# A change to a kernel

A Trainium2 kernel in Tile. Each change is traced through the code before it is run; then its result is given, and at the end why.

## The inputs

From the reference program:

~~~python
D_MODEL = 1024
BATCH = 1
SEQ = 1024
DEPTH = 1
DEC_BATCH = 1
DEC_SEQ = 64
PAST_LEN = 512
CHUNK = 64
RET_HEADS = 4
RET_DK = 128
RET_DV = 128
GLA_HEADS = 4
GLA_DK = 64
GLA_DV = 128
GLA_RANK = 16
GLA_TAU = 16.0
D_FF = 2816
CONV_W = 3
ROPE_BASE = 10000.0
EPS = 1e-6
RET_W = RET_HEADS * RET_DV
GLA_W = GLA_HEADS * GLA_DV
MIX_W = RET_W + GLA_W
IN_WIDTHS = (RET_HEADS * RET_DK, RET_HEADS * RET_DK, RET_W, RET_W,
             GLA_HEADS * GLA_DK, GLA_HEADS * GLA_DK, GLA_W, GLA_W, GLA_RANK)
D_IN = sum(IN_WIDTHS)
kernel_name = "hybrid_retention_gla_convffn_stream_step"
_drawn_inputs = setup_inputs
def setup_inputs(seed: int = 0) -> dict:
    key = jax.random.key(seed)
    ks = jax.random.split(key, 24)
    n = jax.random.normal
    f = jnp.float32
    return {
        "x_prompt": n(ks[0], (BATCH, SEQ, D_MODEL), f),
        "x_sample": n(ks[1], (DEC_BATCH, DEC_SEQ, D_MODEL), f),
        "c_prompt": n(ks[2], (BATCH, D_MODEL), f),
        "c_sample": n(ks[3], (DEC_BATCH, D_MODEL), f),
        "state_ret": 0.5 * n(ks[4], (DEPTH, DEC_BATCH, RET_HEADS, RET_DK, RET_DV), f),
        "state_gla": 0.5 * n(ks[5], (DEPTH, DEC_BATCH, GLA_HEADS, GLA_DK, GLA_DV), f),
        "cache_ffn_conv": n(ks[6], (DEPTH, DEC_BATCH, CONV_W - 1, D_FF), f),
        "w_ada": 0.3 * D_MODEL ** -0.5 * n(ks[7], (DEPTH, D_MODEL, 6 * D_MODEL), f),
        "b_ada": 0.02 * n(ks[8], (DEPTH, 6 * D_MODEL), f),
        "g_norm_mix": 1.0 + 0.05 * n(ks[9], (DEPTH, D_MODEL), f),
        "w_in": D_MODEL ** -0.5 * n(ks[10], (DEPTH, D_MODEL, D_IN), f),
        "w_a2": GLA_RANK ** -0.5 * n(ks[11], (DEPTH, GLA_RANK, GLA_HEADS * GLA_DK), f),
        "b_a2": 0.1 * n(ks[12], (DEPTH, GLA_HEADS * GLA_DK), f),
        "g_ret_norm": 1.0 + 0.05 * n(ks[13], (DEPTH, RET_W), f),
        "g_gla_norm": 1.0 + 0.05 * n(ks[14], (DEPTH, GLA_W), f),
        "w_out": MIX_W ** -0.5 * n(ks[15], (DEPTH, MIX_W, D_MODEL), f),
        "g_norm_ffn": 1.0 + 0.05 * n(ks[16], (DEPTH, D_MODEL), f),
        "w_ffn_in": D_MODEL ** -0.5 * n(ks[17], (DEPTH, D_MODEL, 2 * D_FF), f),
        "conv_w": 0.5 * n(ks[18], (DEPTH, CONV_W, D_FF), f),
        "conv_b": 0.02 * n(ks[19], (DEPTH, D_FF), f),
        "w_ffn_out": D_FF ** -0.5 * n(ks[20], (DEPTH, D_FF, D_MODEL), f),
        "g_final": 1.0 + 0.05 * n(ks[21], (D_MODEL,), f),
    }
def setup_inputs(seed=0):
    import zlib
    import numpy as np
    out = dict(_drawn_inputs(seed))
    spreads = {}
    factors = {'state_gla': 5.733,
     'cache_ffn_conv': 5.81,
     'g_ret_norm': 8.0,
     'g_gla_norm': 8.0,
     'conv_b': 34.574}
    for name, (base, spread) in spreads.items():
        noise = np.random.default_rng([zlib.crc32(name.encode()), seed]).standard_normal(out[name].shape)
        drawn = base * np.exp(spread * noise) if base else spread * noise
        out[name] = __import__('jax').numpy.asarray(drawn.astype(out[name].dtype))
    for name, factor in factors.items():
        out[name] = (out[name] * factor).astype(out[name].dtype)
    return out
~~~

## The kernel

This version passes the check below. Parts that the changes do not touch are left out, as marked.

~~~python
from contextlib import ExitStack
from functools import partial
from types import SimpleNamespace
import numpy as np
import concourse.bass as bass
import concourse.tile as tile
from concourse import mybir
from concourse.masks import make_identity
from concourse._compat import with_exitstack
F32 = mybir.dt.float32
F32R = mybir.dt.float32r
I32 = mybir.dt.int32
AF = mybir.ActivationFunctionType
ALU = mybir.AluOpType
PSUM = bass.MemoryType.PSUM
P = 128
# ... lines 17 to 20 left out
CW = 384
# ... lines 22 to 39 left out
KK_ON_VECTOR = (1, 3, 5)
# ... lines 41 to 68 left out
        self.flow, self.eng, self.rate, self.fixed = flow, eng, rate, fixed
# ... lines 70 to 82 left out
class Flow:
# ... lines 84 to 87 left out
    def start(self, gen, delay=0.0):
        s = [gen, self.t + delay, False, False]
        self.side.append(s)
# ... lines 91 to 113 left out
class Order:
    def __init__(self, slots, slack):
        self.ops, self.slack = [], slack
        self.bufs, self.got, self.freed = slots, {k: [] for k in slots}, {}
    def op(self, eng, cost, fn, deps=(), get=None, put=(), late=0.15, at=0.0):
        o = SimpleNamespace(eng=eng, cost=cost, fn=fn, deps=list(deps), get=get, put=put,
                            late=late, at=at, rank=0.0, end=None)
        self.ops.append(o)
        return o
    def emit(self):
# ... lines 124 to 142 left out
        while left:
# ... lines 144 to 149 left out
            if o.get:
                self.got[o.get[0]].append(o.get[1])
# ... lines 152 to 163 left out
):
    nc = tc.nc
    ctx.enter_context(tc.manual_schedule())
    flow = Flow()
    T = nc.tensor
    V = Engine(flow, nc.vector, 960.0, 0.08)
    S = Engine(flow, nc.scalar, 1200.0, 0.09)
    G = Engine(flow, nc.gpsimd, 470.0, 0.09)
# ... lines 172 to 181 left out
    def bank(pool=ps_mm, tag="mm"):
# ... lines 183 to 186 left out
    G.memset(ones, 1.0)
    def rows(ap):
        return ap.rearrange("(k p) -> k p", p=P)
    def mm(out, lhsT, rhs, start, stop, more=False):
        T.matmul(out, lhsT, rhs, start=start, stop=stop, skip_group_check=more)
        n = int(np.prod(rhs.shape[1:]))
        flow.t += max(n / 2400 + 0.0025, 0.108) if rhs.dtype == F32R else max(n / 600, 0.213)
    def tr(out, in_, n=P):
        T.transpose(out=out, in_=in_, identity=ident[0:n, 0:n])
        flow.t += 0.11
    def mm3(out, trip, first=True, last=True, tick=True):
        n = len(trip)
        for i, (sh, sl, mh, ml) in enumerate(trip):
            mm(out, sh, mh, first and i == 0, False)
            mm(out, sh, ml, False, False)
            mm(out, sl, mh, False, last and i == n - 1)
# ... lines 203 to 207 left out
    def ring_load(src, nk, ncol):
# ... lines 209 to 211 left out
        ring.append([False])
# ... lines 213 to 219 left out
    def plan(src, nk, ncol):
        units.append((src, nk, ncol))
    def load_unit():
        loaded.append((*ring_load(*units[len(loaded)]), flow.t))
    def split_unit():
# ... lines 225 to 229 left out
        S.copy(out=hi, in_=raw)
# ... lines 231 to 233 left out
        lows.append((low, flow.t + LOW_WAIT))
        split.append((hi, lo))
    def do_lows(force=False):
        while lows and (force or flow.t >= lows[0][1]):
            lows.pop(0)[0]()
# ... lines 239 to 245 left out
    flow.pump = pump
    def take(n=1):
        out = []
        for u in range(done[0], done[0] + n):
# ... lines 250 to 256 left out
            out.append(split[u])
# ... lines 258 to 265 left out
    def rsqrt_steps(v, n, tag, out, w=P):
        ii = smallp[0].tile([P, n], I32, tag=tag + "i", name=tag + "i", bufs=2)[0:w]
        V.tensor_scalar(out=ii, in0=v.bitcast(I32), scalar1=1, scalar2=None,
                        op0=ALU.logical_shift_right)
        yield
        jj = smallp[0].tile([P, n], I32, tag=tag + "j", name=tag + "j", bufs=2)[0:w]
        V.tensor_scalar(out=jj, in0=ii, scalar1=-1, scalar2=0x5F3759DF,
                        op0=ALU.mult, op1=ALU.add)
# ... lines 274 to 285 left out
        out.append(r)
# ... lines 287 to 299 left out
    def load_x(t):
# ... lines 301 to 303 left out
        else:
            G.memset(xt[SMP:P, :], 0.0)
            nc.sync.dma_start(out=xt[0:SMP, :], in_=x_sample[0])
    wt = {}
    def wa_load(which, q, half):
        wa = wt[which, q, half] = headp.tile([P, 4, 256], F32, tag="wa", name="wa", bufs=WA_BUFS)
        c0 = which * D + q * 256
        nc.sync.dma_start(out=wa, in_=w_ada[0, half * 512:half * 512 + 512, c0:c0 + 256]
# ... lines 312 to 316 left out
    at = 0
# ... lines 318 to 329 left out
    T.transpose(out=pv[:, 0:16], in_=cr, identity=ident[0:16, 0:16])
    S.activation(out=csil.rearrange("p k j -> p j k"),
                 in_=pv[:, 0:16].rearrange("p (j k) -> p j k", j=2), func=AF.Silu)
# ... lines 333 to 340 left out
        V.tensor_copy(out=v1, in_=pv[:, 0:NV1])
        V.tensor_scalar(out=bp1, in0=vec("bada", 0, 48), scalar1=1.0, scalar2=None, op0=ALU.add)
        V.tensor_scalar(out=ghalf, in0=vec("ggla", 0, 4), scalar1=0.5, scalar2=None, op0=ALU.mult)
# ... lines 344 to 368 left out
        S.activation(out=junk, in_=xs[c * 3 + j], func=AF.Square, accum_out=ssqs[c][:, j:j + 1])
    def norm_steps(c):
        vv = small.tile([P, 3], F32, tag="vv", name="vv", bufs=3)
        V.tensor_scalar(out=vv, in0=ssqs[c], scalar1=1.0 / D, scalar2=EPS, op0=ALU.mult,
                        op1=ALU.add)
# ... lines 374 to 384 left out
    S.copy(out=c4[:, :, 0:2], in_=csil)
    V.tensor_tensor(out=c4[:, :, 2:4], in0=csil, in1=c4[:, :, 0:2].bitcast(F32), op=ALU.subtract)
    fold = const.tile([4, 2], F32, name="fold")
    V.tensor_tensor(out=fold, in0=ident[0:4, 0:2], in1=ident[0:4, 2:4], op=ALU.add)
    def wa_hi(which, q, half):
        wa = wt[which, q, half]
        hi = headp.tile([P, 4, 256], F32R, tag="whi", name="whi", bufs=WH_BUFS)
        S.copy(out=hi, in_=wa)
        wt[which, q, half] = (hi, wa)
    def wa_lo(which, q, half):
        hi, wa = wt[which, q, half]
        lo = headp.tile([P, 4, 256], F32R, tag="wlo", name="wlo", bufs=WL_BUFS)
        V.tensor_tensor(out=lo, in0=wa, in1=hi.bitcast(F32), op=ALU.subtract)
        wt[which, q, half] = (hi, lo)
    def mod_mm(which, q, half, low):
        if half + low == 0:
            wt[which, q] = bank(ps_o, "o")
        pr = wt[which, q]
        hi, lo = wt[which, q, half]
        for i in range(4):
            kk = half * 4 + i
            if low:
                mm(pr[0:2, 0:256], c4[:, kk, 0:2], lo[:, i, :], False, kk == KD - 1)
            else:
                mm(pr[0:4, 0:256], c4[:, kk, :], hi[:, i, :], kk == 0, False)
    def mod_copy(which, q):
        sr = wt[which, q, "r"] = headp.tile([4, 256], F32, tag="rows", name="rows", bufs=1)
        S.copy(out=sr, in_=wt[which, q][0:4, 0:256])
    def mod_turn(which, q):
        sr = wt[which, q, "r"]
        pm = wt[which, q, "m"] = bank(ps_st, "st")
        for i in range(2):
            mm(pm[:, 2 * i:2 * i + 2], sr[:, i * P:(i + 1) * P], fold, True, True)
# ... lines 418 to 420 left out
    def accumulate(acc, w, kk, j):
        if kk == 0:
            V.tensor_scalar(out=acc, in0=w, scalar1=csil[:, kk, j:j + 1], scalar2=None,
                            op0=ALU.mult)
        else:
            V.scalar_tensor_tensor(out=acc, in0=w, scalar=csil[:, kk, j:j + 1], in1=acc,
                                   op0=ALU.mult, op1=ALU.add)
    def mod_loads(todo, out):
        for which, dst, q in todo:
            for kk in range(0, KD, 2):
                while not ring_free() or len(loaded) <= len(split) or len(out) > 1:
                    yield 0.3
                out.append((*ring_load(w_ada[0, kk * P:(kk + 2) * P, which * D + q * 512:
                                             which * D + q * 512 + 512], 2, 512), flow.t))
                yield 0.3
    def mod_piece(which, dst, q, loads):
        accs = [attn.tile([P, 512], F32, tag=f"acc{j}", name=f"acc{j}", bufs=1) for j in range(2)]
        for kk in range(0, KD, 2):
            while not loads or flow.t < loads[0][2] + 5.0:
                yield 0.3
            raw, used, _ = loads.pop(0)
            for i in range(2):
                for j in range(2):
                    while V.behind() > VECTOR_LIMIT or S.behind() > SCALAR_LIMIT:
                        yield 0.3
                    if j and phase[0] == "ret":
                        if kk + i == 0:
                            S.activation(out=accs[1], in_=raw[:, i, :], func=AF.Copy,
                                         scale=csil[:, 0, 1:2])
                        else:
                            pr = qkp.tile([P, 512], F32, tag="gt", name="prod", bufs=2)
                            S.activation(out=pr, in_=raw[:, i, :], func=AF.Copy,
                                         scale=csil[:, kk + i, 1:2])
                            G.tensor_tensor(out=accs[1], in0=accs[1], in1=pr, op=ALU.add)
                    else:
                        accumulate(accs[j], raw[:, i, :], kk + i, j)
# ... lines 457 to 461 left out
        sums = small.tile([P, 4, 2], F32, tag="msum", name="msum", bufs=2)
# ... lines 463 to 528 left out
        S.copy(out=h[c][k][0], in_=hw[c, k])
# ... lines 530 to 532 left out
    def make_h(c, k):
# ... lines 534 to 536 left out
        h_lo(c, k, G)
# ... lines 538 to 561 left out
    def ev_gla(p, name, scale):
        lst = qk[p, name] = []
        slots = qs if name == "q" else ks
        def f(c, w, ps):
            t = slots.get()
            if w < CW:
                G.memset(t[:, w:CW], 0.0)
            S.mul(out=t[:, 0:w], in_=ps[:, 0:w], mul=scale)
            lst.append(t)
        return f
    def gate_gla(m):
        def f(c, w, ps):
# ... lines 574 to 580 left out
            else:
                V.scalar_tensor_tensor(out=gt[:, 0:w], in0=gt[:, 0:w], scalar=1.0,
                                       in1=ps[:, 0:w], op0=ALU.add, op1=ALU.mult)
                G.tensor_tensor(out=mt[:, 0:w], in0=mt[:, 0:w], in1=gt[:, 0:w], op=ALU.mult)
# ... lines 585 to 595 left out
    def enter_gla():
        head_ctx.close()
        attn = attn_ctx.enter_context(tc.tile_pool(name="attn", bufs=3, reuse_waits="tile"))
        glap = gla_ctx.enter_context(tc.tile_pool(name="glap", bufs=3, reuse_waits="tile"))
        rga = glap.tile([P, KD, 16], F32, tag="rga", name="rga", bufs=1)
        nc.sync.dma_start(out=rga, in_=w_in[0, :, C_GA:C_GA + 16].rearrange("(k p) c -> p k c", p=P))
        wa2 = glap.tile([32, 256], F32, name="wa2", bufs=1)
        for i in range(2):
            nc.sync.dma_start(out=wa2[16 * i:16 * i + 16, :], in_=w_a2[0])
        tmask = glap.tile([P, 128 + 64 * len(LEVELS)], I32, name="tmask", bufs=1)
        nc.sync.dma_start(out=tmask, in_=t_mask)
        wga = glap.tile([P, KD, 32], F32R, tag="wga", name="wga", bufs=1)
        S.copy(out=wga[:, :, 0:16], in_=rga)
        V.tensor_tensor(out=wga[:, :, 16:32], in0=rga, in1=wga[:, :, 0:16].bitcast(F32),
                        op=ALU.subtract)
        return attn, glap, wga, wa2, tmask
# ... lines 612 to 620 left out
    def add_wa(which, q):
        for half in range(2):
            if (which, q) != (SC, 0):
                ld[which, q, half] = op("SP", 1.46, partial(wa_load, which, q, half),
                                         get=("wa", (which, q, half)))
    def add_unit():
# ... lines 627 to 629 left out
        ul[u] = op("Pool", 2.3, lambda: lows.pop(0)[0](G), [uh[u]] + ([ul[u - 1]] if u else []))
    def add_mod(which, q):
        prev = []
        for half in range(2):
            a = (which, q, half)
# ... lines 635 to 638 left out
            for low in range(2):
                prev = [op("PE", 0.44 if q else 0.86, partial(mod_mm, which, q, half, low),
                           [lo if low else hi] + prev, get=("o", (which, q)) if half + low == 0 else None,
# ... lines 642 to 649 left out
    def add_norm(c):
        sq = [op("ACT", 1.04, partial(norm_sum, c, j), [ld["x", c, j]] if c else [], late=DMA_LATE)
              for j in range(3)]
        steps = norm_steps(c)
        prev = sq
        for _ in range(12):
            prev = [op("DVE", 0.07, partial(next, steps, None), prev)]
        scl[c] = [op("DVE", 0.66, partial(norm_scale, c, j, V), prev) for j in range(3)]
    def add_h(c, k):
        t = op("PE", 0.33, partial(h_turn, c, k), scl[c], get=("sc", (c, k)))
        m = ("ACT", 0.56, S) if k % 2 else ("DVE", 0.6, V)
        a = op(*m[:2], partial(h_mod, c, k, m[2]), [t, sto[SC, k // 2], sto[SH, k // 2]],
               get=("hf", (c, k)), put=(("sc", (c, k)),))
        b = op("ACT", 0.42, partial(h_hi, c, k), [a])
        lov[c, k] = op("Pool", 0.95, partial(h_lo, c, k, G), [b], put=(("hf", (c, k)),))
    def add_first(k):
        for u in range(3):
            prev = [lov["f", u]] if k else []
            lov["f", u] = op("PE", 0.48, partial(first3, 0, b0, (k,), (u,)),
                             [lov[0, k], ul[u]] + prev)
    for which, q in LOADS:
        if which == "u":
            add_unit()
        elif which == "x":
            ld["x", 1, q] = op("SP", 1.46, partial(load_x, 3 + q))
        else:
            add_wa(which, q)
    vop = op("PE", 0.1, vec_turn, at=VEC_AT, get=("sc", "v"))
    vop = op("DVE", 0.4, vec_copy, [vop], put=(("sc", "v"),))
    add_mod(SC, 0)
    add_norm(0)
    add_mod(SH, 0)
    for q in range(4):
        add_h(0, 2 * q)
        add_h(0, 2 * q + 1)
        add_first(2 * q)
        add_first(2 * q + 1)
        if q == NORM1_AT:
            add_norm(1)
        if q == 3:
            for k in range(H_AHEAD):
                add_h(1, k)
        if q < 3:
            add_mod(SC, q + 1)
            add_mod(SH, q + 1)
    order.t = {"SP": LOADS_AT, "ACT": 4.1, "DVE": 4.0, "Pool": 2.0, "PE": 4.0}
    order.emit()
    for j in range(3):
        load_x(6 + j)
    for i in range(3):
        ev3[i](0, WID[0], b0[i])
    hs = [(c, k) for c in (1, 2) for k in range(KD)]
    for i in range(2 * KD):
        c, k = hs[i]
        if k == 0:
            banks = [bank() for _ in range(3)]
        if i + H_AHEAD < 2 * KD:
            make_h(*hs[i + H_AHEAD])
        first3(c, banks, (k,))
        if i == 0:
            for j in range(3):
                norm_sum(2, j)
        if i == 2:
            for _ in norm_steps(2):
                pass
            for j in range(3):
                norm_scale(2, j, S)
        if k == KD - 1:
            for m in range(3):
                ev3[m](c, WID[c], banks[m])
        if i == 2 * KD - H_AHEAD:
            attn, glap, wga, wa2, tmask = enter_gla()
    release(3)
    while len(loaded) < 5:
        load_unit()
    split_unit()
    split_unit()
    do_lows(True)
    vs = Slots(attn, [P, 3, 256], "v", 3)
    att = glap.tile([P, 3, 2, P], F32, name="att", bufs=1)
# ... lines 730 to 738 stand in the diff
        sbd.append(z)
    ons = Slots(glap, [P, 3, 2, P], "on", 1)
    vts = {}
    def vproj(c0):
        u = take(2)
        vt = vts[c0] = []
        for c in range(NC3):
            v = vs.get()
            for j in range(3):
                ps = bank()
                trip = []
                for k in range(KD):
                    hi, lo = u[k // 4]
                    a = h[c][k]
                    sl = slice(j * P, (j + 1) * P)
                    trip.append((a[0][:, sl], a[1][:, sl], hi[:, k % 4, :], lo[:, k % 4, :]))
                mm3(ps[:, 0:256], trip)
                S.copy(out=v[:, j, :], in_=ps[:, 0:256])
                flow.tick()
            vt.append(v)
        release(2)
    ga, bt = [], [[], []]
    def decays():
        es, bs, due = [], [], []
        for p in range(2):
            for c in range(NC3):
                w = WID[c]
                px = bank(ps_sc, "sc")
                mm(px[:, 0:w], wa2[:, p * P:(p + 1) * P], ga[c][:, 0:w], True, True)
                e = attn.tile([P, CW], F32, tag=("t1", "t2")[p], name="e", bufs=3)
                b = glap.tile([P, CW], F32, tag="b", name="b", bufs=6)
                S.activation(out=e[:, 0:w], in_=px[:, 0:w], func=AF.Abs, bias=vec("ba2", p))
                V.tensor_scalar(out=b[:, 0:w], in0=px[:, 0:w], scalar1=vec("ba2", p), scalar2=0.0,
                                op0=ALU.add, op1=ALU.min)
                es.append(e)
                bs.append(b)
                yield 1.2
        for func, arg in ((AF.Exp, {"scale": -1.0}), (AF.Ln, {"bias": 1.0})):
            S.busy += TABLE_LOAD
            for i, (e, b) in enumerate(zip(es, bs)):
                w = WID[i % NC3]
                S.activation(out=e[:, 0:w], in_=e[:, 0:w], func=func, **arg)
                if func == AF.Ln:
                    if w < CW:
                        G.memset(b[:, w:CW], 0.0)
                    G.after(S)
                    G.tensor_tensor(out=b[:, 0:w], in0=b[:, 0:w], in1=e[:, 0:w], op=ALU.subtract)
                    due.append(G.busy)
        S.busy += TABLE_LOAD
        for p in range(2):
            for c in range(NC3):
                while flow.t < due[3 * p + c] - 1.0:
                    yield 0.3
                b = bs[3 * p + c]
                V.after(G)
                for j in range(3):
                    sl = slice(j * P, (j + 1) * P)
                    V.tensor_tensor_scan(out=b[:, sl], data0=ones.broadcast_to([P, P]),
                                         data1=b[:, sl], initial=0.0, op0=ALU.mult, op1=ALU.add)
                bt[p].append(b)
                due[3 * p + c] = V.busy
                yield 0.3
    def gla(p, c0):
        for hd in range(2):
            nc.sync.dma_start(out=sbd[2][hd * 64:hd * 64 + 64, hd, :],
                              in_=state_gla[0, 0, 2 * p + hd])
        ops = []
        for c in range(NC3):
            ops += [(c, o) for o in ("diag", 0, 1, 2, "kh", 3, "qe", 4, 5, 6)]
# ... lines 808 to 814 stand in the diff
            if o == "qe":
                qe = live[c, "qe"] = attn.tile([P, CW], F32, tag="qe", name="qe", bufs=2)
                S.activation(out=qe, in_=b, func=AF.Exp, scale=1.0 / GTAU)
                eL = live[c, "eL"] = small.tile([P, 3], F32, tag="eL", name="eL", bufs=2)
                S.activation(out=eL, in_=b3[:, :, P - 1], func=AF.Exp, scale=1.0 / GTAU)
            elif o == "kh":
                kh = live[c, "kh"] = attn.tile([P, CW], F32, tag="t1", name="kh", bufs=3)
                G.tensor_tensor(out=kh.rearrange("p (j t) -> p j t", t=P), in0=b3,
                                in1=b3[:, :, P - 1:P].broadcast_to([P, 3, P]), op=ALU.subtract)
                S.after(G)
                S.activation(out=kh, in_=kh, func=AF.Exp, scale=-1.0 / GTAU)
# ... lines 826 to 832 stand in the diff
                S.after(G)
                S.activation(out=dv[:, :, 0:cc], in_=dv[:, :, 0:cc], func=AF.Exp,
                             scale=-1.0 / GTAU)
                S.activation(out=dv[:, :, cc:2 * cc], in_=dv[:, :, cc:2 * cc], func=AF.Exp,
                             scale=1.0 / GTAU)
        def pre2(c, o):
            q, k = qk[p, "q"][c], qk[p, "k"][c]
            if isinstance(o, int):
                (V if o in KK_ON_VECTOR else G).after(S)
            if o == "qe":
                qe = live[c, "qe"]
                G.tensor_tensor(out=qe, in0=qe, in1=q, op=ALU.mult)
            elif o == "kh":
                kh = live[c, "kh"]
                V.tensor_tensor(out=kh, in0=kh, in1=k, op=ALU.mult)
# ... lines 848 to 864 stand in the diff
        def fin(c, o):
            q, k = qk[p, "q"][c], qk[p, "k"][c]
            if o == "diag":
                for hd in range(2):
                    r = slice(hd * 64, hd * 64 + 64)
                    pd = bank(ps_sc, "sc")
                    for j in range(3):
                        sl = slice(j * P, (j + 1) * P)
                        mm(pd[:, sl], k[r, sl], q[r, sl], True, True)
                    V.copy_predicated(
                        out=att[:, :, hd, :],
                        mask=tmask[:, 0:P][:, None, :].broadcast_to([P, 3, P]),
                        data=pd[:, 0:CW].rearrange("p (j t) -> p j t", t=P))
            elif o == "kh":
                kh = live.pop((c, "kh"))
                pk = bank(ps_sc, "sc")
                for j in range(3):
                    tr(pk[:, j * P:(j + 1) * P], kh[:, j * P:(j + 1) * P])
                khT = live[c, "khT"] = attn.tile([P, CW], F32, tag="kT", name="khT", bufs=2)
# ... lines 884 to 894 stand in the diff
                    out=ao[:, :, :, 1, :],
                    mask=tmask[:, mo:mo + 64].rearrange("p (n t) -> p n t", t=cc)[:, None, :, :]
                    .broadcast_to([P, 6, 64 // cc, cc]),
                    data=pl[:, 0:CW].rearrange("p (g n t) -> p g n t", g=6, t=cc))
            elif o != "qe":
                j = o[1]
                if j == 0:
                    live[c, "on"] = (ons.get(),
                                     small.tile([P, 6], F32, tag="gss", name="gss", bufs=2))
                on, ss = live[c, "on"]
                v, qe, khT, eL = vts[c0][c], live[c, "qe"], live[c, "khT"], live[c, "eL"]
                gi = c * 3 + j
                sst = cur["s"] if gi < 8 else sbd[2]
                sl = slice(j * P, (j + 1) * P)
                po = bank(ps_o, "o")
                pst = po[:, 256:512]
                if sst is not None:
                    mm(po[:, 0:256], qe[:, sl], sst.rearrange("p h e -> p (h e)"), True, False)
                for hd in range(2):
                    mm(po[:, hd * P:(hd + 1) * P], att[:, j, hd, :], v[:, j, hd * P:(hd + 1) * P],
                       sst is None, sst is None or hd == 1)
                mm(pst, khT[:, sl], v[:, j, :], True, True)
                ns = sbd[gi % 2]
                for hd in range(2):
                    r = slice(hd * 64, hd * 64 + 64)
                    if sst is None:
                        V.tensor_copy(out=ns[r, hd, :], in_=pst[r, hd * P:(hd + 1) * P])
                    else:
                        V.scalar_tensor_tensor(out=ns[r, hd, :], in0=sst[r, hd, :],
                                               scalar=eL[r, j:j + 1],
                                               in1=pst[r, hd * P:(hd + 1) * P], op0=ALU.mult,
                                               op1=ALU.add)
                S.copy(out=on[:, j, :, :], in_=po[:, 0:256])
                for hd in range(2):
                    junk = small.tile([P, P], mybir.dt.bfloat16, tag="junk", name="junk", bufs=2)
                    S.activation(out=junk, in_=on[:, j, hd, :], func=AF.Square,
                                 accum_out=ss[:, 2 * j + hd:2 * j + hd + 1])
                cur["s"] = ns
                if gi >= 7:
                    dst = o_gla_p if gi == 7 else o_gla_s
                    for hd in range(2):
                        nc.sync.dma_start(out=dst[0, 0, 2 * p + hd],
                                          in_=ns[hd * 64:hd * 64 + 64, hd, :])
                if j == 2:
                    vs.free()
                    tails_.append(flow.start(gla_tail(p, c, on, ss), 1.0))
        pres = [x for x in ops if not isinstance(x[1], tuple)]
        due, at = {}, 0
        while p == 0 and len(bt[0]) < DECAYS_FIRST:
            yield 0.3
        for c, o in ops:
            goal = len(pres)
            if (c, o) in pres:
                goal = min(goal, pres.index((c, o)) + LEVELS_AHEAD + 1)
            elif c < NC3 - 1:
                goal = pres.index((c + 1, "diag")) + OUT_AHEAD
            while at <= goal and at <= len(pres):
                if at < len(pres):
                    pc, po = pres[at]
                    while len(bt[p]) <= pc or len(qk[p, "q"]) <= pc or len(qk[p, "k"]) <= pc:
                        yield 0.5
                    while max(G.behind(), S.behind()) > LEVEL_LIMIT:
                        yield 0.2
                    pre1(pc, po)
                if at:
                    pre2(*pres[at - 1])
                    due[pres[at - 1]] = max(V.busy, G.busy, S.busy)
                at += 1
                yield LEVEL_STEP
            while isinstance(o, tuple) and len(vts.get(c0, ())) <= c:
                yield 0.5
            while flow.t < due.get((c, o), 0.0) + LEVEL_LATE:
                yield 0.2
            if isinstance(o, tuple):
                while V.behind() > OUT_LIMIT:
                    yield 0.2
            fin(c, o)
            yield OUT_STEP if isinstance(o, tuple) else 0.2
    tails_ = []
    def gla_tail(p, c, on, ss):
        w = WID[c]
        ms = small.tile([P, 6], F32, tag="ms", name="ms", bufs=2)
        V.tensor_scalar(out=ms, in0=ss, scalar1=1.0 / P, scalar2=EPS, op0=ALU.mult, op1=ALU.add)
# ... lines 978 to 988 left out
        for hd in range(2):
# ... lines 990 to 1003 left out
    for c in range(NC3):
        w = WID[c]
        ps = bank()
        for k in range(KD):
            mm(ps[0:32, 0:w], wga[:, k, :], h[c][k][0][:, 0:w], k == 0, False)
            mm(ps[0:16, 0:w], wga[:, k, 0:16], h[c][k][1][:, 0:w], False, k == KD - 1)
        gt = glap.tile([32, CW], F32, tag="ga", name="ga", bufs=3)
        S.copy(out=gt[:, 0:w], in_=ps[0:32, 0:w])
        ga.append(gt)
# ... lines 1013 to 1041 left out
    def ev_ret(hd, name):
        lst = qk[hd, "r" + name] = []
        slots = qs if name == "q" else ks
        def f(c, w, ps):
            s0 = c * CW
            t = slots.get()
            t1 = attn.tile([P, CW], F32, tag="t1", name="t1", bufs=3)
            t2 = attn.tile([P, CW], F32, tag="t2", name="t2", bufs=3)
            V.tensor_tensor(out=t1[:, 0:w], in0=ps[:, 0:w], in1=tcos[:, s0:s0 + w], op=ALU.mult)
            V.tensor_tensor(out=t2[0:64, 0:w], in0=ps[64:128, 0:w], in1=tsin[64:128, s0:s0 + w],
                            op=ALU.mult)
            V.tensor_tensor(out=t2[64:128, 0:w], in0=ps[0:64, 0:w], in1=tsin[0:64, s0:s0 + w],
                            op=ALU.mult)
            if w < CW:
                G.memset(t[:, w:CW], 0.0)
            G.tensor_tensor(out=t[:, 0:w], in0=t1[:, 0:w], in1=t2[:, 0:w], op=ALU.add)
            lst.append(t)
# ... lines 1059 to 1072 left out
    def ret(hd, c0, vo, last):
# ... lines 1074 to 1077 left out
        for c in range(NC3):
# ... lines 1079 to 1083 left out
            for j in range(3):
                sl = slice(j * P, (j + 1) * P)
                mm(psc[:, sl], k[:, sl], q[:, sl], True, True)
            att = attn.tile([P, 3, P], F32, tag="qe", name="ratt", bufs=2)
# ... lines 1088 to 1090 left out
            for j in range(3):
                sl = slice(j * P, (j + 1) * P)
                tr(pk[:, sl], k[:, sl])
            kz = attn.tile([P, CW], F32, tag="kT", name="kz", bufs=2)
# ... lines 1095 to 1109 left out
            for j in range(3):
                gi = c * 3 + j
                sl = slice(j * P, (j + 1) * P)
# ... lines 1113 to 1116 left out
                if sst is not None:
                    mm(po[:, P:2 * P], q[:, sl], sst, True, True)
                mm(po[:, 0:P], att[:, j, :], v[:, j, vo:vo + P], True, True)
                mm(pst, kz[:, sl], v[:, j, vo:vo + P], True, True)
# ... lines 1121 to 1142 left out
            tails_.append(flow.start(ret_tail(hd, c, on, mv), 1.0))
# ... lines 1144 to 1146 left out
        V.tensor_scalar(out=ve, in0=mv[:, :, 1], scalar1=EPS, scalar2=None, op0=ALU.add)
# ... lines 1148 to 1186 left out
    def split_mix(c):
        w = WID[c]
        for i, k in enumerate((4, 5, 6, 7, 0, 1, 2, 3)):
            mh, ml = act_pair()
            S.copy(out=mh[:, 0:w], in_=mix[c][k][:, 0:w])
            (V if i % 2 else G).tensor_tensor(out=ml[:, 0:w], in0=mix[c][k][:, 0:w],
# ... lines 1193 to 1228 left out
    V.tensor_tensor(out=fold64, in0=ident[:, 0:SMP], in1=ident[:, SMP:P], op=ALU.add)
# ... lines 1230 to 1240 left out
        V.tensor_tensor(out=out, in0=a, in1=b, op=ALU.subtract)
    def plus(out, a, b):
        V.tensor_tensor(out=out, in0=a, in1=b, op=ALU.add)
    def cut(hi, lo, src):
        S.copy(out=hi, in_=src)
        V.tensor_tensor(out=lo, in0=src, in1=hi.bitcast(F32), op=ALU.subtract)
# ... lines 1247 to 1250 left out
    def load_x(n):
# ... lines 1252 to 1257 left out
        cs = slice(m * P, (m + 1) * P)
# ... lines 1259 to 1261 left out
        if c == 2:
            G.memset(xt[SMP:P, 2, :], 0.0)
# ... lines 1264 to 1286 left out
    def norm2(c, sqs):
        pn = pair("dA") if c < 2 else pair("dX")
        vv = fw.tile([P, 3], F32, tag="vv", name="vv", bufs=2)
        for j in range(3):
            mm(pn[:, 0, j:j + 1], sqs[:, j * P:(j + 1) * P], ones, True, True)
        V.tensor_scalar(out=vv, in0=pn[:, 0, 0:3], scalar1=1.0 / D, scalar2=EPS, op0=ALU.mult,
                        op1=ALU.add)
        rstd = rsqrt(vv, 3, "n")
        yield 2.5
        for j in range(3):
            mm(pn[:, 1, j * P:(j + 1) * P], rstd[:, j:j + 1].broadcast_to([P, P]), ident, True,
               True)
        for k in range(KD):
# ... lines 1300 to 1306 left out
            elif k == 3:
                sums_b(1, 2 * CW - HT, HT, G)
# ... lines 1309 to 1319 left out
    raws, sums, combos, freed = {}, {}, {}, set()
# ... lines 1321 to 1352 left out
        sums[q, n] = True
# ... lines 1354 to 1384 left out
    for c in range(NC3):
        w = WID[c]
        sqs = wo.tile([P, CW], F32, tag="sqs", name="sqs", bufs=2)
        if w < CW:
            G.memset(sqs[:, w:CW], 0.0)
        for n, m in enumerate(M_ORDER[c]):
# ... lines 1391 to 1394 left out
            if 0 < i < NC3 * KD - 3:
                xr.append(load_x(i + 3))
# ... lines 1397 to 1434 left out
        if c < 2:
            n2.append(flow.start(norm2(c, sqs), 3.0))
    flow.drain(*n2)
    flow.pump = lambda: None
# ... lines 1439 to 1446 left out
    def dst(q, n, half):
        o = 2 if q % 2 == 0 else 0
        return abt[q, n][:, o + half * HT:o + half * HT + HT]
    def view(ap):
        return ap.rearrange("p (b t) -> p b t", b=2)
    def conv(q, n):
        f = q // 2 + KF * n
        ab = abt[q, n]
        def first():
            cv = cvt[q // 2, n] = ab_tile("cv")
            G.tensor_copy(out=tails[:, 0, :, f], in_=ab[:, SEQ:SEQ + 2])
            G.tensor_copy(out=tails[:, 1, :, f], in_=ab[:, T2:T2 + 2])
# ... lines 1459 to 1474 left out
    def gate(q, n):
# ... lines 1476 to 1485 left out
        small_lo.append(lo)
    def y_sums(q):
# ... lines 1488 to 1491 left out
        def one():
            while small_lo:
                small_lo.pop(0)()
# ... lines 1495 to 1498 left out
        def two():
# ... lines 1500 to 1506 left out
        aux.extend([("D", one, 1.4), ("D", two, 1.4)])
    def run_aux(budget):
        while aux:
# ... lines 1510 to 1512 left out
            aux.pop(0)
# ... lines 1514 to 1517 left out
    def product(q, p, k0=0, k1=4):
# ... lines 1519 to 1524 left out
        for k in range(k0, k1):
            for a, b in ((0, 0), (0, 1), (1, 0)):
                for c in range(2):
                    mm(o[:, c, 0:HQ], t[:, a, k, :], x[:, b, k, c * HQ:(c + 1) * HQ],
                       first and k == 0 and a + b == 0, k == 3 and a == 1, not first)
    def evict_in(q, p):
        if p == 1:
            for n in range(2):
                abt[q, n] = ab_tile("ab" if q % 2 else "ab0")
                if q % 2 == 0:
                    G.memset(abt[q, n][:, 0:2], 0.0)
# ... lines 1536 to 1581 left out
        S.copy(out=cw, in_=pv[:, 0, 0:88])
        S.copy(out=ch, in_=pv[:, 0, 88:132])
# ... lines 1584 to 1589 left out
        V.tensor_tensor(out=et, in0=w1, in1=c1, op=ALU.mult)
# ... lines 1591 to 1632 left out
    V.tensor_scalar(out=negG, in0=G2[:, :, 0], scalar1=-1.0, scalar2=None, op0=ALU.mult)
# ... lines 1634 to 1749 left out
    def prep_out(n):
        st = osteps[n]
        kind, p = st[:2]
        if kind == "M":
            i = st[2]
            c, y = main_slots(n)
            w = rw.pop(n) if p == 7 else C1[:, i]
            cut(c[:, 0], c[:, 1], w)
            cut(y[:, 0], y[:, 1], ry.pop(n))
        elif kind == "A":
            u, i, k = st[2:]
            c = oc[n] = wp.tile([P, 2, 2, 256], F32R, tag="hi", name="hi", bufs=3)
            cs = slice(u * 256, u * 256 + 256)
            if p == 5:
                w = C2[:, i:i + k, cs]
            elif p == 4:
                t, v = rw.pop(n)
# ... lines 1767 to 1769 left out
            else:
                w = rw.pop(n)[:, 0:k]
# ... lines 1772 to 1783 left out
    def prep_b():
# ... lines 1785 to 1790 left out
        cut(t[:, 0], t[:, 1], rb.pop(b_order[n]))
# ... lines 1792 to 1794 left out
    def add_to(k, half, src, sign=1, a=0, b=512):
        o, src = x3[k][half][:, a:b], src[:, a:b]
        V.scalar_tensor_tensor(out=o, in0=src, scalar=G2[:, k, 0:1] if sign > 0 else
                               negG[:, k:k + 1], in1=o, op0=ALU.mult, op1=ALU.add)
# ... lines 1799 to 1802 left out
    def triple(o, w, wl, y, first, last, more):
        mm(o, w, y[:, 0], first, False, more)
        mm(o, w, y[:, 1], False, False, more)
        mm(o, wl, y[:, 0], False, last, more)
    def sample_mm(o, f, hi, lo, first, last, more):
        if first:
            mm(o, spart(f), hi, True, False, more)
        mm(o[0:SMP], spart(f)[:, 0:SMP], lo, False, False, more)
        if not first:
            mm(o, spart(f), hi, False, last, more)
    def finish(pts, w, nj, ssq, dst_of):
        vv = fw.tile([P, 4], F32, tag="vv4", name="vv4", bufs=2)[0:w, 0:nj]
        V.scalar_tensor_tensor(out=vv, in0=ssq[0:w, 0:nj, 0], scalar=EPS, in1=ssq[0:w, 0:nj, 1],
                               op0=ALU.add, op1=ALU.add)
# ... lines 1817 to 1828 left out
        S.activation(out=junk[0:pt.shape[0]], in_=pt, func=AF.Square, scale=D ** -0.5,
                     accum_out=ssq)
    def half_of(b):
        return lambda t: t[:, b * 512:b * 512 + 512]
    def final_sample(srs):
        po = sm()
        for m in range(KD):
            mm(po[:, m * SMP:(m + 1) * SMP], srs[m // 4][:, (m % 4) * P:(m % 4 + 1) * P], fold64,
# ... lines 1837 to 1845 left out
        for b in range(2):
# ... lines 1847 to 1850 left out
            pts.append((pt[0:SMP], half_of(b), None))
        yield 2.5
        yield from finish([pts], SMP, 1, ssq, lambda j: y_sample[0])
    def final_first():
        for g in range(2):
            ssq = fw.tile([P, 4, 2], F32, tag="ssq", name="ssq", bufs=2)
            pts = []
            for j in range(2):
                pts.append([])
                for b in range(2):
# ... lines 1861 to 1865 left out
                    pts[j].append((pt, half_of(b), None))
# ... lines 1867 to 1893 left out
    def late_gain(j):
        yt = wp.tile([P, D], F32, tag="raw" if j < 3 else "lo", name="yt", bufs=3)
        yts.append(yt)
        pt, cols = late[j][0]
        V.tensor_tensor(out=cols(yt), in0=pt, in1=cols(gbc), op=ALU.mult)
# ... lines 1899 to 1901 left out
        V.scalar_tensor_tensor(out=vv, in0=ss[:, :, 0], scalar=EPS, in1=ss[:, :, 1], op0=ALU.add,
                               op1=ALU.add)
# ... lines 1904 to 1913 left out
    for n, st in enumerate(osteps):
# ... lines 1915 to 1945 left out
        c = oc[n - 3] if kind == "B" and st[5] == 1 else oc.pop(n) if kind != "B" else oc[n]
        if kind == "M":
# ... lines 1948 to 1952 left out
            y = oy.pop(n)
            for m in range(4):
                ms = slice(m * P, (m + 1) * P)
# ... lines 1956 to 1960 left out
            if i == KF - 1:
                for m in range(4):
                    if p == 1:
                        lazy.append((m, m, 0, mn[m]))
                    elif p == 6:
                        lazy.append((m, m, 1, mn[m]))
                    else:
                        lazy.append((m, 4 + m, 0, mn[m]))
                if p == 7:
                    lazy += [(m, m, 1, mn[m], -1) for m in range(4)]
        elif kind == "A":
# ... lines 1972 to 1980 left out
            for m in range(2):
                ms = slice(m * P, (m + 1) * P)
# ... lines 1983 to 1985 left out
            for j in range(k):
                f, l = i + j == 0, i + j == KF - 1
                cs = slice(u * 256, u * 256 + 256)
# ... lines 1989 to 1996 left out
            oy.pop(n, None)
            if i + k == KF:
# ... lines 1999 to 2008 left out
                if u and p in (2, 4):
                    sr = fw.tile([P, 512], F32, tag="ws", name="sr", bufs=2)
                    S.copy(out=sr, in_=sb)
                    srs.append(sr)
# ... lines 2013 to 2027 left out
        for _ in range(2 if len(lazy) > 4 or n > len(osteps) - 11 else 1):
            if lazy:
                add_to(*lazy.pop(0)[1:])
# ... lines 2031 to 2048 left out
def _tables():
# ... lines 2050 to 2053 left out
    cos, sin = np.cos(ang).T, np.sin(ang).T
# ... lines 2055 to 2065 left out
    for c in LEVELS:
        j = np.arange(64)
        t = (j // c) * 2 * c + c + j % c
        masks.append((i[:, None] // (2 * c) == t[None, :] // (2 * c)) & (i[:, None] % (2 * c) < c))
    return {
        "t_cos": np.ascontiguousarray(t_cos), "t_sin": np.ascontiguousarray(t_sin),
        "t_dec": (dec * sc).astype(f), "t_xi": np.ascontiguousarray(xi.T).astype(f),
# ... lines 2073 to 2081 left out
def kernel(**inputs):
# ... lines 2083 to 2087 left out
    for name in _INS + _TAB:
        a = np.ascontiguousarray(inputs[name] if name in _INS else tabs[name])
        arrays[f"in_{name}_dram"] = a
        args.append(nc.dram_tensor(f"in_{name}_dram", a.shape, mybir.dt.from_np(a.dtype),
                                   kind="ExternalInput").ap())
    for i, shape in enumerate(_OUTS):
        args.append(nc.dram_tensor(f"out_{i}_dram", shape, F32, kind="ExternalOutput").ap())
# ... lines 2095 to 2098 left out
~~~

## The check

Each version is built for the chip and then run in the instruction-level simulator with its race detector on. The run must end, and the outputs must be finite and agree with the reference within bounds. A version can fail by a data race, a semaphore race, a deadlock, NaN or inf, wrong values, a read of memory that it has not written, or a refusal by the build. The simulator fills memory that was never written with NaN and refuses most reads of bytes that still belong to an earlier tile. Tile gives a tile its slot at its first write; tiles of one tag take their slots in the order in which the code first writes them, while other ready work may be reordered; a deadlock over slots is found when the kernel is built. The race detector takes semaphore waits and drains, with what follows from them, as order. Queue order serves between TensorE's matmuls and transposes, except in the row-tile case below; on another engine it does not order a compute instruction's write after an earlier compute instruction's read, whatever the distance. It also counts as data races, when nothing orders them, two engines on one PSUM bank and 32-partition quadrant, reads included; two matmuls from different row tiles of one tiling mode into one bank and quadrant; and two Pool instructions in which different Q7 cores both read or both write the same 16 partitions, the cores being counted from each operand's start partition. A wait on an engine's compute instruction covers its earlier compute instructions. Most reads of SBUF or PSUM bytes last written under another tensor's name are refused, padding included.

## Change 1, to the kernel above

~~~diff
--- before.py
+++ after.py
@@ -730,9 +730,7 @@
     G.memset(att, 0.0)
     qbd, sbd = [], []
     for i in range(QBD_BUFS):
-        z = glap.tile([P, 3, 2, 64], F32, name=f"qbd{i}", bufs=1)
-        G.memset(z, 0.0)
-        qbd.append(z)
+        qbd.append(glap.tile([P, 3, 64], F32, name=f"qbd{i}", bufs=1))
     for i in range(3):
         z = glap.tile([P, 2, P], F32, name=f"sbd{i}", bufs=1)
         G.memset(z, 0.0)
@@ -808,7 +806,7 @@
             ops += [(c, ("out", j)) for j in range(3)]
         live = {}
         cur = {"s": None}
-        lev = [0]
+        lev = [0, 0]
         def pre1(c, o):
             b = bt[p][c]
             b3 = b.rearrange("p (j t) -> p j t", t=P)
@@ -826,7 +824,9 @@
             elif isinstance(o, int):
                 cc = LEVELS[o]
                 bv = b.rearrange("p (n t) -> p n t", t=2 * cc)
-                dd = live[c, "d", o] = attn.tile([P, CW], F32, tag="t1", name="dd", bufs=3)
+                dd = live[c, "d", o] = attn.tile([P, CW], F32, tag=("t1", "t2")[lev[1] % 2],
+                                                 name="dd", bufs=3)
+                lev[1] += 1
                 dv = dd.rearrange("p (n t) -> p n t", t=2 * cc)
                 G.tensor_tensor(out=dv, in0=bv, in1=bv[:, :, cc - 1:cc]
                                 .broadcast_to([P, CW // (2 * cc), 2 * cc]), op=ALU.subtract)
@@ -848,17 +848,15 @@
             elif isinstance(o, int):
                 cc = LEVELS[o]
                 dd = live.pop((c, "d", o))
-                kk = attn.tile([P, CW], F32, tag="t2", name="kk", bufs=3)
-                (V if o in KK_ON_VECTOR else G).tensor_tensor(out=kk, in0=k, in1=dd, op=ALU.mult)
+                def half(x, i):
+                    return x.rearrange("p (n two t) -> p n two t", two=2, t=cc)[:, :, i, :]
+                (V if o in KK_ON_VECTOR else G).tensor_tensor(
+                    out=half(dd, 0), in0=half(k, 0), in1=half(dd, 0), op=ALU.mult)
                 z = qbd[lev[0] % QBD_BUFS]
                 lev[0] += 1
-                qv = q.rearrange("p (j n two t) -> p j n two t", j=3, two=2, t=cc)
-                d5 = dd.rearrange("p (j n two t) -> p j n two t", j=3, two=2, t=cc)
-                for hd in range(2):
-                    r = slice(hd * 64, hd * 64 + 64)
-                    V.tensor_tensor(out=z[r, :, hd, :].rearrange("p j (n t) -> p j n t", t=cc),
-                                    in0=qv[r, :, :, 1, :], in1=d5[r, :, :, 1, :], op=ALU.mult)
-                live[c, "z", o] = (kk, z)
+                V.tensor_tensor(out=z.rearrange("p j (n t) -> p (j n) t", t=cc), in0=half(q, 1),
+                                in1=half(dd, 1), op=ALU.mult)
+                live[c, "z", o] = (dd, z)
                 if o == 6:
                     qs.free()
                     ks.free()
@@ -884,11 +882,14 @@
                 S.copy(out=khT, in_=pk[:, 0:CW])
             elif isinstance(o, int):
                 cc = LEVELS[o]
-                kk, z = live.pop((c, "z", o))
+                dd, z = live.pop((c, "z", o))
                 pl = bank(ps_sc, "sc")
                 for j in range(3):
-                    mm(pl[:, j * P:(j + 1) * P], kk[:, j * P:(j + 1) * P],
-                       z[:, j, :, :].rearrange("p h t -> p (h t)"), True, True)
+                    for hd in range(2):
+                        r = slice(hd * 64, hd * 64 + 64)
+                        T.matmul(pl[:, j * P + hd * 64:j * P + hd * 64 + 64],
+                                 dd[r, j * P:(j + 1) * P], z[r, j, :], start=True, stop=True)
+                        flow.t += 0.107
                 ao = att.rearrange("p j h (n two t) -> p (j h) n two t", two=2, t=cc)
                 mo = 128 + 64 * o
                 V.copy_predicated(
~~~

### Trace

1. The hunks, in order.
- Hunk 1: `qbd{i}` shrinks from `[P, 3, 2, 64]` to `[P, 3, 64]` in `glap`, and its `G.memset` goes.
- Hunk 2: `lev` gains a second counter.
- Hunk 3: `dd` in `pre1` alternates between tags `t1` and `t2` of `attn`, both `bufs=3`.
- Hunk 4: `kk` (tag `t2`) goes. `k` is multiplied into half 0 of `dd` in place, and one VectorE instruction writes all of `z`.
- Hunk 5: `fin` issues six K=64 matmuls into `pl` (pool `ps_sc`, tag `sc`) in place of three K=128 ones, through `T.matmul` directly.

2. Is `z` read unwritten without the memset? The memset supplied the zero blocks of a block-diagonal operand, and that layout is gone. The new write is `out=z.rearrange("p j (n t) -> p (j n) t", t=cc)` over all 128 partitions. With cc=64 it has shape [128, 3, 64]; with cc=1, [128, 192, 1]. `half(q, 1)` has `CW // (2*cc)` groups: 384/128 = 3 for cc=64 and 384/2 = 192 for cc=1. The shapes agree, and all 192 columns are written in `pre2` before `fin` pops `(c, "z", o)`. The memset ordered only the first write to `z`, so no needed wait leaves with it.

3. Is `dd` wholly written before the matmuls read 128 columns of it? `G.tensor_tensor(out=dv, ...)` writes all 384 columns under the name `dd`, and the two `Exp` activations rewrite both halves. The inputs are padded for the short chunk by `G.memset(b[:, w:CW], 0.0)` and `G.memset(t[:, w:CW], 0.0)`. Every byte read has a writer.

4. Do the values change? Half 0 of `dd` becomes `k * exp(-(b - b_mid)/16)`, which is what `kk` held there. Half 1 keeps `exp((b - b_mid)/16)` where `kk` held `k` times it. Columns of the stationary operand become output partitions of `pl`. The mask in `_tables` has the factor `(i[:, None] % (2 * c) < c)`, so `copy_predicated` keeps only partitions from half 0. The discarded ones are finite, since `b` falls along a block and half 1 lies in (0, 1].

5. Do the output columns match the reader? `pl[:, j*P + hd*64 : ... + 64]` gives columns 0:64 for (0,0), 64:128 for (0,1), 128:192 for (1,0), up to 320:384 for (2,1). The reader takes `g=6` groups of 64 in `(j h)` order, the same layout. The contraction over partitions `r` alone equals the old contraction over 128 partitions with the other head zeroed. Each matmul has `start=True, stop=True`; the start flag clears written-bits and leaves data, and nothing accumulates, so the six results stand.

6. Is the in-place multiply legal and ordered? `out` and `in1` are the same pattern, element for element. All operands are SBUF from partition 0, which GpSimd may use and which keeps the Q7 cores on their own partitions. For levels 0, 2, 4, 6 GpSimd writes half 0 while VectorE reads half 1; the bytes are disjoint. The read of half 0 after the `Exp` and the matmul after the multiply are tile dependencies on `dd`, for which Tile places waits. Both VectorE inputs of the `z` write start at partition 0.

7. Can the slots deadlock? `dd` now lives until `fin`, not `pre2`. The order of `pres` for one chunk is diag, 0, 1, 2, kh, 3, qe, 4, 5, 6. For c=0, `lev[1]` runs 0 to 6: levels 0, 2, 4, 6 take `t1`, levels 1, 3, 5 take `t2`, and `kh` takes `t1`. For c=1 it runs 7 to 13 and the parity flips; c=2 repeats c=0. At `fin` of index i, `pre1` has run up to index i + `LEVELS_AHEAD` + 1. With a lead of 1, three entries are live; in c=0, (2, kh, 3) holds two `t1` slots and one `t2`. With a lead of 2, (2, kh, 3, qe) still holds two `t1`. The `e` tiles of `decays` share both tags, three each, and are released by the GpSimd subtracts. `LEVELS_AHEAD`, `OUT_AHEAD`, `QBD_BUFS` and the placement of `decays` are left out, so the count cannot be finished. The printed lines show no cycle. The rotation of `z` by `lev[0]` is unchanged.

8. Space: `qbd` halves, and the tags keep their size and depth. No sum is needed.

9. The matmul operands. `dd[r, ...]` is [64, 128] and `z[r, j, :]` is [64, 64], both fp32 and both starting at the same partition, 0 or 64. The Trainium skill, "TensorE: Matmul & The Clock Gate", states that the row tile position follows the start partition of the operands. So hd=0 is row tile 0 and hd=1 is row tile 64, in one tiling mode of 64 rows by 128 columns. The operands are legal.

10. Do two row tiles write one bank and quadrant? `pl = bank(ps_sc, "sc")` stands outside both loops. The 384 fp32 columns take 1536 bytes per partition, inside one 2 KiB bank. Each matmul has M=128 and writes all four quadrants. The sequence into that bank is row tile 0, 64, 0, 64, 0, 64. The Trainium skill, "PSUM — Partial Sum Buffer", states that different row tiles cannot access one bank at the same time, that software must synchronize them, and that disjoint columns in a bank and quadrant still collide.

11. Does anything order the pair? No instruction stands between (j=0, hd=0) and (j=0, hd=1); `flow.t += 0.107` only moves a Python estimate. The two write disjoint columns and read disjoint partitions, so they share no bytes, and Tile gives two TensorE instructions queue order only. Both depend on the same producers of `dd` and `z`, so those waits are met before the first. Only TensorE queue order remains, and the check does not accept it across row tiles. The `diag` branch shows the contrast: `pd = bank(ps_sc, "sc")` stands inside `for hd in range(2)`, so each row tile has its own PSUM tile. The old level code had a single K=128 row tile, which the zeroed `qbd` blocks made possible.

12. Weighing. Unwritten reads, values, layout and space close in steps 2 to 5 and 8. A slot deadlock would be met first, at build, but it is only possible and depends on constants left out. The collision of steps 10 and 11 follows from printed lines and holds on every schedule. It first occurs at `fin(0, 0)` for p=0, between the matmuls into `pl[:, 0:64]` and `pl[:, 64:128]`. The forecast is a data race in the form of a PSUM bank conflict between row tiles.

Verdict before the run: it fails with a data race (chance of passing: 5 in 100).

### Result

The version failed with a data race.

~~~text
PsumBankConflict: PSUM bank conflict (core 0): PE WRITE(sc_1481) and the earlier PE WRITE(sc_1481) both use PSUM bank 4, partitions 0-31, and nothing orders them: the earlier instruction is PE instruction #693 and engine PE is only synchronized with PE instructions through #683. PSUM collision: two Tensor Engine matmuls from different row tiles (stationary operands at SBUF partitions 0 and 64, tiling mode 64x128) write the same PSUM bank quadrant (partitions 0-127 and 0-127) without ordering. The PE array runs different row tiles of one tiling mode concurrently; on trn2 this is NRT error 1004 (PSUM_COLLISION) at 4 or more fp32 columns per matmul and silently wrong sums at 1-2 columns.
Prior Instruction I-1482 :  PE Matmult wait:S[Pool_49]>=48 out=[dt.float32@sc_1481_set:[[512, 128], [1, 64]]] in=[dt.float32@qbd0_1075_set:[[192, 64], [1, 64]], dt.float32@dd_1394_set:[[384, 64], [1, 128]]] start_tensor_calc=True stop_tensor_calc=True tile_size=(64, 128) tile_position=(0, 0) 
Current Instruction I-1483 :  PE Matmult out=[dt.float32@sc_1481_set+64:[[512, 128], [1, 64]]] in=[dt.float32@qbd0_1075_set+12288:[[192, 64], [1, 64]], dt.float32@dd_1394_set+24576:[[384, 64], [1, 128]]] start_tensor_calc=True stop_tensor_calc=True tile_size=(64, 128) tile_position=(64, 0) 
~~~

## Trying a fix

Steps 10 and 11 found it. I-1482 and I-1483 are the `hd=0` and `hd=1` matmuls of `j=0` into `sc_1481`, bank 4, at tile positions (0, 0) and (64, 0). PE #693 has no wait behind it. Each row tile needs its own PSUM tile.

~~~diff
--- before.py
+++ after.py
@@ -884,18 +884,18 @@
                 cc = LEVELS[o]
                 dd, z = live.pop((c, "z", o))
-                pl = bank(ps_sc, "sc")
-                for j in range(3):
-                    for hd in range(2):
-                        r = slice(hd * 64, hd * 64 + 64)
-                        T.matmul(pl[:, j * P + hd * 64:j * P + hd * 64 + 64],
+                mo = 128 + 64 * o
+                for hd in range(2):
+                    r = slice(hd * 64, hd * 64 + 64)
+                    pl = bank(ps_sc, "sc")
+                    for j in range(3):
+                        T.matmul(pl[:, j * 64:(j + 1) * 64],
                                  dd[r, j * P:(j + 1) * P], z[r, j, :], start=True, stop=True)
                         flow.t += 0.107
-                ao = att.rearrange("p j h (n two t) -> p (j h) n two t", two=2, t=cc)
-                mo = 128 + 64 * o
-                V.copy_predicated(
-                    out=ao[:, :, :, 1, :],
-                    mask=tmask[:, mo:mo + 64].rearrange("p (n t) -> p n t", t=cc)[:, None, :, :]
-                    .broadcast_to([P, 6, 64 // cc, cc]),
-                    data=pl[:, 0:CW].rearrange("p (g n t) -> p g n t", g=6, t=cc))
+                    ao = att[:, :, hd, :].rearrange("p j (n two t) -> p j n two t", two=2, t=cc)
+                    V.copy_predicated(
+                        out=ao[:, :, :, 1, :],
+                        mask=tmask[:, mo:mo + 64].rearrange("p (n t) -> p n t", t=cc)[:, None, :, :]
+                        .broadcast_to([P, 3, 64 // cc, cc]),
+                        data=pl[:, 0:192].rearrange("p (j n t) -> p j n t", j=3, t=cc))
             elif o != "qe":
                 j = o[1]
~~~

Each `pl` now receives matmuls of one row tile only, and a reused slot is written after its `copy_predicated`, as in `diag`. Columns 0:192 hold three groups of 64, which match the three `j` groups of `att` for that head. Each bank is drained before the next is requested, so no second `sc` slot is required. The extra copies may shift the Python-driven interleaving, where a slot deadlock over `t1` or `t2` remains possible but unlikely. Chance of passing: 87 in 100.

The patched version passed the check.

The pass bears out the cure: each `pl` now takes one row tile, and a reused slot waits for the `copy_predicated` that read it. The body of `bank` and the depth of `ps_sc` are left out, so that each call gives a PSUM tile of its own is read from its use in `diag` and from the pass. Nothing of the change is undone. It gives up the single 384-column copy for two of 192 and asks for two `sc` tiles per level. No other printed place needs mending. The patched version was not run on a chip.

## Why change 1 failed

The rule is that matmuls from different row tiles of one tiling mode must not write one PSUM bank and quadrant at once and that software must order them; it stands in the message and in the Trainium skill, "PSUM — Partial Sum Buffer". Before the change, 128-partition operands and the zeroed blocks of `qbd` kept these matmuls in one row tile. A chip would be harmed: that page reports error 1004 at 4 or more fp32 columns, and these matmuls write 64.

The trace in hindsight. The forecast was right, and steps 10 and 11 decided it. Step 12 named the very pair of column ranges that the message reports.

Step 7 missed a fuller window: with a lead of 2, (0, 1, 2, kh) in c=0 holds three `t1` tiles, which is all of `bufs=3`. It rested on the left-out `LEVELS_AHEAD`, `OUT_AHEAD`, `QBD_BUFS` and the placement of `decays`. The result settles it: the build found no slot deadlock.

The patched version keeps the smaller `qbd`, the tag alternation, the in-place multiply into `dd` the single write of `z` and the contraction over `r` alone, and it passed. The column layout of step 5 was replaced.

To carry over. When a change splits a 128-partition matmul into matmuls whose operands start at different partitions, check whether their outputs share a PSUM bank and quadrant. Disjoint columns and TensorE queue order do not separate row tiles of one tiling mode; a separate PSUM tile for each, or a wait, does.
